# A change to a kernel

A Trainium2 kernel in Tile. Each change is traced through the code before it is run; then its result is given, and at the end why.

## The inputs

From the reference program:

~~~python
D_MODEL = 2048
BATCH = 1
SEQ = 256
DEPTH = 2
GRID_W = 64
CTX_LEN = 256
MIX = D_MODEL
N_MIXERS = 4
BR = MIX // N_MIXERS
S5_GSIZE = 16
S5_GROUPS = BR // S5_GSIZE
S5_STATE = 64
HY_ORDER = 2
HY_EMB = 33
HY_BANDS = (HY_EMB - 1) // 2
HY_FFN = 64
HY_SHORT = 3
HY_FAST_DECAY = 0.3
HY_SLOW_DECAY = 1.5
HY_TARGET = 1e-2
RET_HEADS = 4
RET_DK = BR // RET_HEADS
RET_DV = BR // RET_HEADS
RET_CHUNK = 128
GLA_HEADS = 4
GLA_KW = BR // 2
GLA_DK = GLA_KW // GLA_HEADS
GLA_DV = BR // GLA_HEADS
GLA_LR = 16
GLA_TAU = 16.0
GLA_CHUNK = 64
ROPE_BASE = 10000.0
EPS = 1e-6
SEGMENTS = (
    ('s5_u', BR), ('s5_g', BR),
    ('hy_x', 3 * BR), ('hy_g', BR),
    ('ret_q', RET_HEADS * RET_DK), ('ret_k', RET_HEADS * RET_DK), ('ret_v', BR), ('ret_g', BR),
    ('gla_q', GLA_KW), ('gla_k', GLA_KW), ('gla_v', BR), ('gla_lr', 2 * GLA_LR), ('gla_g', BR),
)
SEG_NAMES = tuple(name for name, _ in SEGMENTS)
IN_W = sum(size for _, size in SEGMENTS)
F32 = jnp.float32
~~~

The reference program's inputs, by name, type and shape:

~~~text
x: float32 [1, 256, 2048]
c: float32 [1, 2048]
ctx: float32 [1, 256, 2048]
c_ctx: float32 [2048]
norm_w: float32 [2, 2048]
ada_w: float32 [2, 2048, 6144]
ada_b: float32 [2, 6144]
w_in: float32 [2, 2048, 6688]
w_out: float32 [2, 2048, 2048]
s5_a_re: float32 [2, 2, 32, 64]
s5_a_im: float32 [2, 2, 32, 64]
s5_log_dt: float32 [2, 2, 32]
s5_b_re: float32 [2, 2, 32, 64, 16]
s5_b_im: float32 [2, 2, 32, 64, 16]
s5_c_re: float32 [2, 2, 32, 16, 64]
s5_c_im: float32 [2, 2, 32, 16, 64]
s5_d: float32 [2, 512]
s5_glu_w: float32 [2, 512, 512]
s5_glu_b: float32 [2, 512]
hy_conv_w: float32 [2, 3, 1536]
hy_conv_b: float32 [2, 1536]
hy_w1: float32 [2, 33, 64]
hy_b1: float32 [2, 64]
hy_f1: float32 [2, 64]
hy_w2: float32 [2, 64, 64]
hy_b2: float32 [2, 64]
hy_f2: float32 [2, 64]
hy_w3: float32 [2, 64, 64]
hy_b3: float32 [2, 64]
hy_f3: float32 [2, 64]
hy_w4: float32 [2, 64, 2048]
hy_bias: float32 [2, 2, 512]
ret_norm_w: float32 [2, 512]
gla_gate_w: float32 [2, 2, 16, 256]
gla_gate_b: float32 [2, 2, 256]
gla_norm_w: float32 [2, 512]
final_norm_w: float32 [2048]
~~~

## The kernel

This version passes the check below. Parts that the changes do not touch are left out, as marked.

~~~python
import math
from contextlib import ExitStack
import numpy as np
import concourse.bass as bass
import concourse.tile as tile
from concourse import mybir
from concourse._compat import with_exitstack
F32 = mybir.dt.float32
F32R = mybir.dt.float32r
I32 = mybir.dt.int32
AF = mybir.ActivationFunctionType
OP = mybir.AluOpType
PSUM = bass.MemoryType.PSUM
DRAM = bass.MemoryType.DRAM
D = 2048
KT = D // 128
IN_W = 6688
LC = 256
T = 512
OFF = {'s5_u': 0, 's5_g': 512, 'hy_x': 1024, 'hy_g': 2560, 'ret_q': 3072, 'ret_k': 3584, 'ret_v': 4096,
       'ret_g': 4608, 'gla_q': 5120, 'gla_k': 5376, 'gla_v': 5632, 'gla_lr': 6144, 'gla_g': 6176}
EPS = 1e-6
MAGIC = 12582912.0
# ... lines 24 to 28 left out
PI = float(np.nextafter(np.float32(math.pi), np.float32(0)))
# ... lines 30 to 38 left out
    cs, cd = np.cos(a) + np.sin(a), np.cos(a) - np.sin(a)
# ... lines 40 to 52 left out
    wp = 2.0 * math.pi * np.arange(256, dtype=f8)[:, None] / 256
# ... lines 54 to 71 left out
    ac = pos[:, None] * (10000.0 ** (-np.arange(64, dtype=f8) / 64))
    ang = np.concatenate([ac, al], 0).T
    c['rope'] = np.stack([np.concatenate([np.cos(ang)] * 2, 0), np.concatenate([-np.sin(ang), np.sin(ang)], 0)], 1)
    sm = np.ones((128, 512))
# ... lines 76 to 87 left out
STAGES = (0, 1, 2, 4, 6, 8)
GRP, GRP0 = 4, 4
ENG = {'p': 'pp', 'm': 'pv', 'v': 'vv'}
HOW = 'tvtvtvtv'
CS = 4
QS = 0
EV = 'ss'
POOLW = 4
ELENG0 = 'pv'
ELF = 9
EG = (3, 9)
MARK = lambda label: None
LAST = ['']
def mark(label):
    LAST[0] = label
    MARK(label)
class Net:
    def __init__(self, ctx, tc, I, C):
        self.tc, self.nc, self.I, self.C = tc, tc.nc, I, C
        nc = tc.nc
        self.kp = ctx.enter_context(tc.tile_pool(name="kp", bufs=1))
        self.sm = ctx.enter_context(tc.tile_pool(name="sm", bufs=2))
        self.tp = ctx.enter_context(tc.tile_pool(name="tp", bufs=2))
        self.ps = ctx.enter_context(tc.tile_pool(name="ps", bufs=4, space=PSUM))
        self.dr = ctx.enter_context(tc.tile_pool(name="dr", bufs=2, space=DRAM))
        self.wp = ctx.enter_context(tc.tile_pool(name="wp", bufs=4))
        self.acp = ctx.enter_context(tc.tile_pool(name="acp", bufs=4))
        self.hp = ctx.enter_context(tc.tile_pool(name="hp", bufs=32))
        kp = self.kp
        self.K = {}
        t = kp.tile([128, 400], F32, name="c_kc")
        nc.scalar.dma_start(t, C['kc'])
        self.K.update(ident=t[:, :128], ones=t[:, 128:256], qidx=t[:, 256:320], mdiag=t[:, 320:336],
                      ones1=t[:, 336:400].rearrange("p (v m) -> p v m", v=2))
        self.eps = kp.tile([128, 1], F32, name="eps")
        nc.vector.memset(self.eps, EPS)
        self.hpi = kp.tile([128, 1], F32, name="hpi")
# ... lines 125 to 128 left out
        self.cur = 'A'
    def t2(self):
        return self.tp.tile([128, 512], F32, name="m" + self.cur, tag="m" + self.cur, bufs=NM[self.cur])
    def trt(self):
        return self.tp.tile([128, 512], F32, name="tr", tag="tr", bufs=NTR)
    def hs(self, dt=F32R):
        return self.hp.tile([128, 512], dt, name="hs", tag="hs", bufs=32)
    def const2(self, ap):
        t = self.t2()
        n = 1
        for d in ap.shape[1:]:
            n *= d
        v = t[:ap.shape[0], :n]
        if len(ap.shape) > 2:
            ap = ap.rearrange("p a b -> p (a b)")
        self.nc.scalar.dma_start(v, ap)
        return v
    def pm(self):
        return self.ps.tile([128, 512], F32, name="p" + self.cur, tag="p" + self.cur, bufs=2)
    def pj(self):
        return self.ps.tile([128, 512], F32, name="pj", tag="pj", bufs=3)
    def cp(self, out, in_, eng='s'):
        if eng == 's':
            self.nc.scalar.copy(out, in_)
        elif eng == 'v':
            self.nc.vector.tensor_copy(out, in_)
        else:
            self.nc.gpsimd.tensor_copy(out, in_)
    def tt(self, out, a, b, op, eng='v'):
        (self.nc.vector if eng == 'v' else self.nc.gpsimd).tensor_tensor(out, a, b, op=op)
    def mul(self, out, a, b, eng='v'):
        self.tt(out, a, b, OP.mult, eng)
    def add(self, out, a, b, eng='v'):
        self.tt(out, a, b, OP.add, eng)
    def sub(self, out, a, b, eng='v'):
        self.tt(out, a, b, OP.subtract, eng)
    def stt(self, out, in0, scalar, in1, op0=OP.mult, op1=OP.add):
        self.nc.vector.scalar_tensor_tensor(out, in0, scalar, in1, op0=op0, op1=op1)
    def mm(self, out, lhsT, rhs, start=True, stop=True):
        self.nc.tensor.matmul(out, lhsT, rhs, start=start, stop=stop)
    def tr(self, out, in_):
        p = in_.shape[0]
        self.nc.tensor.transpose(out, in_, self.K['ident'][:p, :p])
    def reduce_2pi(self, r, x, n):
        nc = self.nc
        nc.vector.tensor_scalar(n, x, 1.0 / (2 * math.pi), MAGIC, op0=OP.mult, op1=OP.add)
        nc.vector.tensor_scalar(n, n, MAGIC, None, op0=OP.subtract)
        self.stt(r, n, -C1, x)
        self.stt(r, n, -C2, r)
        self.stt(r, n, -C3, r)
        nc.vector.tensor_scalar(r, r, PI, -PI, op0=OP.min, op1=OP.max)
    def exp_acc(self, out, x, n, r, ni):
# ... lines 181 to 194 left out
        self.stt(out, out, 1.0, ni.bitcast(F32), op0=OP.add, op1=OP.mult)
    def rsqrt_mean(self, r, ss, n, c0=0, g=1):
        r, ss = (x.rearrange("p (g c) -> p g c", g=g)[:, :, c0:] for x in (r, ss))
        self.nc.scalar.activation(r, ss, AF.Sqrt, bias=self.eps[:r.shape[0]], scale=1.0 / n)
        self.nc.vector.reciprocal(r, r)
    VEC = {'norm_w': (0, 16), 'glu_b': (16, 4), 'conv_w': (20, 36), 'conv_b': (56, 12), 'hy_bias': (68, 8),
           'ret_norm': (76, 4), 'gla_norm': (80, 4), 'gate_b': (84, 4)}
    def vectors(self, i):
        nc, I = self.nc, self.I
# ... lines 204 to 212 left out
        v = self.sm.tile([128, 88], F32, name="vec")
        self.cp(v, p[:, :88], 'v')
        return v
    def gla(self, i, v, qd, kd_, vd, lrs, lat_only, y_cb):
        mark(f'gla{i}')
        nc, K = self.nc, self.K
# ... lines 219 to 232 left out
        lo = 256 if lat_only else 0
        gbo = self.VEC['gate_b'][0]
        for ct in range(2):
# ... lines 236 to 243 left out
            QS, KS, QI, SLOT = {}, {}, {}, {}
            for d in range(2):
# ... lines 246 to 271 left out
                dec = self.sm.tile([128, 8], F32, name="dec")
# ... lines 273 to 283 left out
                S = [self.t2(), self.t2()]
# ... lines 285 to 303 left out
            ss = self.sm.tile([128, 8], F32, name="gss")
# ... lines 305 to 337 left out
    def norm_part(self, po, o, ss):
        j = self.sm.tile([128, 128], F32, name="junk")
        self.nc.scalar.activation(j, po, AF.Square, accum_out=ss)
        self.cp(o, po)
    def norm_out(self, o, r, lo, h, y_cb):
        p = self.pm()
        for n, x in enumerate(o):
            self.nc.vector.tensor_scalar(x, x, r[:, n:n + 1], None, op0=OP.mult)
            self.tr(p[:, lo + n * 128:lo + (n + 1) * 128], x)
        y_cb(h, p)
    def ret(self, qd, kd, vd, lat_only, y_cb):
# ... lines 349 to 355 left out
        for h in range(4):
# ... lines 357 to 381 left out
            ss = self.sm.tile([128, 4], F32, name="rss")
# ... lines 383 to 401 left out
    def hy_filters(self, i):
        nc, I, K = self.nc, self.I, self.K
        mark(f'hyf{i}')
        sv = self.sm.tile([128, 6], F32, name="hyv", bufs=1)
# ... lines 406 to 428 left out
        return h
    def hy_kf(self, i, kfd):
        nc, I, K = self.nc, self.I, self.K
        mark(f'hykf{i}')
# ... lines 433 to 483 left out
    def hy_conv(self, v, ct, p, lat_only):
        nc = self.nc
        wo, bo = self.VEC['conv_w'][0], self.VEC['conv_b'][0]
        w = [v[:, wo + j * 12 + ct:wo + j * 12 + ct + 1] for j in range(3)]
        x = self.trt()
        n = 256 if lat_only else 512
        nc.scalar.activation(x[:, :n], p[:, :n], AF.Identity, bias=v[:, bo + ct:bo + ct + 1], scale=w[1])
        xs, pv = (a[:, :n].rearrange("p (s t) -> p s t", t=256) for a in (x, p))
        self.stt(xs[:, :, 1:], pv[:, :, :-1], w[0], xs[:, :, 1:])
        self.stt(xs[:, :, :-1], pv[:, :, 1:], w[2], xs[:, :, :-1])
        return x
    def hyena(self, i, v, kfd, xd, lat_only, y_cb):
        mark(f'hyena{i}')
        nc = self.nc
        ns = 1 if lat_only else 2
# ... lines 499 to 506 left out
        for o in range(2):
            for s in range(ns):
# ... lines 509 to 522 left out
                Y = {}
# ... lines 524 to 565 left out
    def cmul(self, orr, oi, ar, ai, br, bi, t1, t2, eng=('v', 'v')):
        e0, e1 = eng
        self.mul(orr, ar, br, e0)
        self.mul(t1, ai, bi, e0)
        self.sub(orr, orr, t1, e0)
        self.mul(oi, ar, bi, e1)
        self.mul(t2, ai, br, e1)
        self.add(oi, oi, t2, e1)
    def s5_params(self, i):
        mark(f's5par{i}')
        nc, I, K = self.nc, self.I, self.K
        P = {}
# ... lines 578 to 581 left out
        ld = self.sm.tile([32, 2], F32, name="s5ld", bufs=1)
# ... lines 583 to 589 left out
        a_re, a_im, dt, lam, mag, th, r, n, sn, cs, den, t1, co_re, co_im, nr, t8 = (sa[:, k] for k in range(16))
        prm = self.sm.tile([128, 2, 32], F32, name="s5prm", bufs=1)
# ... lines 592 to 605 left out
        nc.scalar.activation(cs, t1, AF.Sin, scale=-1.0, bias=self.hpi)
# ... lines 607 to 630 left out
        py, px = (self.t2().rearrange("p (r g t) -> p r g t", r=2, t=8) for _ in range(2))
        lo, hi = slice(0, 64), slice(64, 128)
# ... lines 633 to 638 left out
        P.update(px=px, py=py, ph=ph, rho=rho)
# ... lines 640 to 644 left out
        cbr = self.sm.tile([128, 33, 16], F32, name="cbr", bufs=1)
        cbi = self.sm.tile([128, 33, 16], F32, name="cbi", bufs=1)
# ... lines 647 to 653 left out
        dq = self.sm.tile([128, 8], F32, name="s5d", bufs=1)
# ... lines 655 to 674 left out
    def s5_gen(self, i, P, hb):
        mark(f's5gen{i}')
        nc, K = self.nc, self.K
# ... lines 678 to 716 left out
        kd = self.dr.tile([128, 240], F32, name="kd")
        nc.sync.dma_start(kd, kc[:, :240])
        M = self.t2()
# ... lines 720 to 731 left out
        ang, cs = t1[:, :256], t1[:, 256:]
# ... lines 733 to 738 left out
        nc.scalar.activation(cs, ang, AF.Sin, scale=-1.0, bias=self.hpi)
# ... lines 740 to 771 left out
        lo, hi = slice(0, 64), slice(64, 128)
# ... lines 773 to 778 left out
        py = self.pm()
        q0 = 32 if lat_only else 0
        nq = 64 - q0
# ... lines 782 to 795 left out
    def s5_store_u(self, ud):
        def f(ct, p):
            x = self.trt()
            self.cp(x.rearrange("p (t q) -> p t q", t=8)[:, ::-1], p.rearrange("p (q t) -> p t q", t=8))
            self.nc.sync.dma_start(ud[ct * 8:(ct + 1) * 8].rearrange("g (i t) q -> (g i) (t q)", t=8), x)
        return f
    def s5_mix(self, i, P, v, ud, lat_only, y_cb):
        nc, I = self.nc, self.I
        nq = 32 if lat_only else 64
        yd = self.dr.tile([32, 128, nq], F32, name=f"yd{i}", bufs=1)
        for b in range(4):
            U = self.t2()
            nc.sync.dma_start(U.rearrange("p (g q) -> p g q", g=8), ud[b * 8:(b + 1) * 8].rearrange("g p q -> p g q"))
            y = self.t2()
            for h in range(2):
                G = P.pop('G0', None) or self.s5_gen(i, P, 2 * b + h)
                self.s5_run(U[:, h * 256:(h + 1) * 256], G, lat_only, y[:, h * 4 * nq:(h + 1) * 4 * nq])
            nc.sync.dma_start(yd[b * 8:(b + 1) * 8].rearrange("g p q -> p g q"), y[:, :8 * nq].rearrange("p (g q) -> p g q", g=8))
        mark(f's5glu{i}')
        g = []
        n = 8 * nq
        gb = self.VEC['glu_b'][0]
        for ct in range(4):
            y = self.t2()
            nc.sync.dma_start(y[:, :n], yd[ct * 8:(ct + 1) * 8].rearrange("g (o t) q -> (g o) (t q)", t=8))
            nc.scalar.activation(y[:, :n], y[:, :n], AF.Gelu_apprx_tanh)
            g.append(y)
        w = []
        for k in range(4):
            x = self.t2()
            nc.sync.dma_start(x, I['s5_glu_w'][i, k * 128:(k + 1) * 128])
            w.append(x)
        for ct in range(4):
            p = self.pm()
            for k in range(4):
                self.mm(p[:, :n], w[k][:, ct * 128:(ct + 1) * 128], g[k][:, :n], start=k == 0, stop=k == 3)
            s = self.t2()
            nc.scalar.activation(s[:, :n], p[:, :n], AF.Sigmoid, bias=v[:, gb + ct:gb + ct + 1])
            o = self.t2()
            tq = lambda x: x[:, :n].rearrange("p (t q) -> p t q", t=8)
            self.mul(o[:, :n].rearrange("p (q t) -> p t q", t=8), tq(g[ct]), tq(s))
            y_cb(ct, o)
    def s5_test(self, i, v, u_src, lat_only, wo):
        ud = self.dr.tile([32, 128, 64], F32, name="ud")
        for ct in range(4):
# ... lines 841 to 843 left out
            self.s5_store_u(ud)(ct, p)
        def cb(ct, o):
            p = self.pm()
            lo = 256 if lat_only else 0
            self.cp(p[:, lo:], o[:, :512 - lo])
            wo(ct, p)
        P = self.s5_params(i)
        self.s5_mix(i, P, v, ud, lat_only, cb)
    def split(self, hi, lo, x, eng='v'):
        self.nc.scalar.copy(hi, x)
        self.sub(lo, x, hi.bitcast(F32), eng)
    def raw(self):
        return self.wp.tile([128, 2, 272], F32, name="raw", tag="raw", bufs=NRAW)
    def whl(self, tag):
        return self.wp.tile([128, 2, 272], F32R, name=tag, tag=tag, bufs=NHL)
    def wpart(self, src, r0, c0, w, step=True, keep=False):
        raw = self.raw()[:, :, :w]
        self.nc.sync.dma_start(raw, src[r0:r0 + 256, c0:c0 + w].rearrange("(k p) c -> p k c", p=128))
        if keep:
            hi, lo = (self.tp.tile([128, 2, 256], F32R, name="m" + t, tag="m" + t, bufs=NM[t])[:, :, :w] for t in 'AB')
        else:
            hi, lo = self.whl('whi')[:, :, :w], self.whl('wlo')[:, :, :w]
        self.nw += 1
        self.split(hi, lo, raw, 'g' if step and self.nw % POOLW == 0 else 'v')
        if step:
            self.due += self.rate
            n = int(self.due)
            self.due -= n
            self.step(n)
        return hi, lo
    def step(self, n=1):
        lab = LAST[0]
        for _ in range(n):
            next(self.bg, None)
        mark(lab)
    def proj_part(self, W, kq, c0, ps, t0, first, last, step=True):
        hi, lo = self.wpart(W, kq * 256, c0, 256, step)
        for j in range(2):
            cs = slice(j * 128, (j + 1) * 128)
            o = ps[j][:, t0:]
            for k in range(2):
                xh, xl = self.hh[kq * 2 + k][:, t0:], self.hl[kq * 2 + k][:, t0:]
                self.mm(o, hi[:, k, cs], xh, start=first and k == 0, stop=False)
                self.mm(o, hi[:, k, cs], xl, start=False, stop=False)
                self.mm(o, lo[:, k, cs], xh, start=False, stop=last and k == 1)
    def proj_t(self, W, c0, ncol, t0, cb, step=True):
        mark(f'pt{int(t0 > 0)}@{c0}')
        for a in range(0, ncol, 256):
            ps = [self.pj(), self.pj()]
            for kq in range(8):
                self.proj_part(W, kq, c0 + a, ps, t0, kq == 0, kq == 7, step)
            for j in range(2):
                cb(a // 128 + j, ps[j])
    def proj_wide(self, W, c0, cb, steps):
        mark(f'pw@{c0}')
        self.cur, cur = 'B', self.cur
        ps = [self.pj(), self.pj(), self.pm(), self.pm()]
        self.cur = cur
        for kq in range(8):
            for a in range(2):
                self.proj_part(W, kq, c0 + a * 256, ps[2 * a:2 * a + 2], 0, kq == 0, kq == 7, False)
                self.step(steps)
        for j in range(4):
            cb(j, ps[j])
    def proj_n(self, W, c0, w, toks, cb, banks=None, order=range(8), step=True, keep=False):
        mark(f'pn{len(toks)}@{c0}')
        per = 1 if keep else 512 // w
        banks = [b() for b in banks or [self.pj] * (-(-len(toks) // per))]
        parts = {}
        def part(nq):
            if nq not in parts:
                parts[nq] = self.wpart(W, order[nq] * 256, c0, w, step, keep)
            return parts[nq]
        def block(nq, n):
            hi, lo = part(nq)
            tk = slice(toks[n] * 128, (toks[n] + 1) * 128)
            o = banks[n // per][:, n % per * w:(n % per + 1) * w]
            for k in range(2):
                kk = order[nq] * 2 + k
                mm = lambda a, b, start, stop: self.nc.tensor.matmul(o, a, b, start=start, stop=stop, skip_group_check=per > 1)
                mm(self.hh[kk][:, tk], hi[:, k], nq == 0 and k == 0 and n % per == 0, False)
                mm(self.hh[kk][:, tk], lo[:, k], False, False)
                mm(self.hl[kk][:, tk], hi[:, k], False, nq == 7 and k == 1)
        out = lambda n: cb(toks[n], banks[n // per][:, n % per * w:(n % per + 1) * w])
        if keep:
            for n in range(len(toks)):
                for nq in range(8):
                    block(nq, n)
                out(n)
            return
        for nq in range(8):
            for n in range(len(toks)):
                block(nq, n)
        for n in range(len(toks)):
            out(n)
    def silu_c(self):
        nc = self.nc
        sc = self.kp.tile([128, KT, 32], F32, name="sc")
        nc.vector.memset(sc, 0.0)
        c2 = self.kp.tile([128, 2, KT], F32, name="c2")
        nc.sync.dma_start(c2[:, 0], self.I['c'].rearrange("b (p k) -> p (b k)", k=KT))
        nc.sync.dma_start(c2[:, 1], self.I['c_ctx'].rearrange("(p k) -> p k", k=KT))
        nc.scalar.activation(sc[:, :, 0:2], c2.rearrange("p v k -> p k v"), AF.Silu)
        self.sc = sc
    def ada(self, i, cols, n, group, done):
        nc = self.nc
        w = n // 2
        p = self.ps.tile([128, 512], F32, name="pa", tag="pa", bufs=1)[:, :w]
        src = self.I['ada_w'][i].rearrange("(p k) c -> p k c", k=KT)
        wl = min(n, 512)
        nk = 512 // wl
        loads = [(k, s, a) for k in range(0, KT, nk) for s in range(2) for a in range(0, n, wl)]
        todo = []
        for m, (k, s, a) in enumerate(loads):
            mark(f'ada{i}')
            x = self.raw().rearrange("p a b -> p (a b)")[:, :512].rearrange("p (k c) -> p k c", k=nk)
            nc.sync.dma_start(x, src[:, k:k + nk, cols[s] + a:cols[s] + a + wl])
            for dk in range(nk):
                for b in range(0, wl, w):
                    todo.append((2 * s + (a + b) // w, k + dk, x[:, dk, b:b + w]))
            if (m + 1) % group == 0:
                for j, kk, xx in todo:
                    self.mm(p[j * 32:(j + 1) * 32], self.sc[:, kk], xx, start=kk == 0, stop=kk == KT - 1)
                todo = []
            if m < len(loads) - 1:
                yield
        r = self.sm.tile([128, 256], F32, name="adr", bufs=1)[:, :w]
        self.cp(r, p)
        done(r)
        yield
    def ada_cols(self, r, adab, k0, m):
        n = r.shape[1] // 128
        p = self.ps.tile([128, 512], F32, name="pa", tag="pa", bufs=1)
        for s in range(n):
            self.tr(p[:, s * 128:(s + 1) * 128], r[:, s * 128:(s + 1) * 128])
        pv = p[:, :n * 128].rearrange("p (s j w) -> p j s w", s=n, w=32)
        for sec in range(2):
            b = adab[:, sec * 16 + k0:sec * 16 + k0 + 2 * n].rearrange("p (j s) -> p j s", s=n)[:, :, :, None].to_broadcast([128, 2, n, 2])
            mv = m[:, sec, k0:k0 + 2 * n].rearrange("p (j s) v -> p j s v", s=n)
            self.add(mv, pv[:, 2 * sec:2 * sec + 2, :, 0:2], b)
    def ada_feat(self, i, f0, n, m, adab, group=GRP):
        return self.ada(i, (f0, 2048 + f0), n, group, lambda r: self.ada_cols(r, adab, f0 // 128, m))
    def ada_el(self, i, cols, nv, done, eng):
        nc = self.nc
        src = self.I['ada_w'][i].rearrange("(p k) c -> p k c", k=KT)
        p = None
        todo, acc = [], {}
        def take():
            nonlocal p
            s, k, x = todo.pop(0)
            mark(f'ada{i}')
            for v in range(nv):
                if k == 0:
                    acc[s, v] = self.acp.tile([128, 512], F32, name="acc", tag="acc", bufs=NACC)
# ... lines 998 to 1007 left out
        def total(s):
            nonlocal p
            mark(f'ada{i}')
            if s == 0:
                p = self.ps.tile([128, 512], F32, name="pa", tag="pa", bufs=1)[:, :256]
            for v in range(nv):
                for a in range(2):
                    j = 2 * s + a
                    self.mm(p[j * 32:(j + 1) * 32], self.K['ones1'][:, v], acc[s, v][:, a * 256:(a + 1) * 256],
                            start=v == 0, stop=v == nv - 1)
        for s in range(2):
            for k in range(KT):
# ... lines 1020 to 1023 left out
                if len(todo) > ELAG:
                    take()
                if s == 1 and k == ELAG + TLAG - 1:
                    total(0)
                yield
        while todo:
            take()
        for _ in range(TLAG):
            yield
        total(1)
        r = self.sm.tile([128, 256], F32, name="adr", bufs=1)[:, :256]
        self.cp(r, p)
        done(r)
        yield
    def ada_feat_el(self, i, f0, m, adab, eng):
        return self.ada_el(i, (f0, 2048 + f0), 2, lambda r: self.ada_cols(r, adab, f0 // 128, m), eng)
    def ada_gate(self, i, how):
        def done(a):
            def f(r):
                self.nc.sync.dma_start(self.gd[i][:, a], r)
            return f
        for a in range(2):
            cols = (4096 + a * 1024, 4608 + a * 1024)
            yield from self.ada(i, cols, 512, GRP, done(a)) if how[a] == 't' else self.ada_el(i, cols, 2 - i, done(a), ENG[how[a]])
    def gate_row(self, i, v, j):
        nc = self.nc
        x, b = self.t2(), self.t2()
        for b_ in range(2):
            nc.sync.dma_start(x[:, b_ * 256:(b_ + 1) * 256], self.gd[i][(2 * (j % 2) + b_) * 32 + v, j // 2].partition_broadcast(128))
        nc.sync.dma_start(b, self.I['ada_b'][i, 4096 + j * 512:4096 + (j + 1) * 512].partition_broadcast(128))
        self.add(x, x, b, 'g')
        return x
    def adab_cols(self, i):
        rows = self.t2()[:48, :128]
        self.nc.gpsimd.dma_start(rows, self.I['ada_b'][i].rearrange("(n p) -> n p", p=128))
        p = self.pm()
        self.tr(p[:, :48], rows)
        b = self.sm.tile([128, 48], F32, name="adab")
        self.cp(b, p[:, :48], 'v')
        return b
    def sumsq(self, ss, n, x):
        j = self.trt()[:, :x.shape[1]]
        self.nc.scalar.activation(j, x, AF.Square, accum_out=ss[:, n:n + 1])
    def rstd(self, ss):
        nt = ss.shape[1]
        s = self.sm.tile([128, 4], F32, name="xs1")[:, :nt]
        self.nc.vector.reduce_sum(s, ss, axis=mybir.AxisListType.X)
        r = self.sm.tile([128, 4], F32, name="xrs")[:, :nt]
        self.rsqrt_mean(r, s, D)
        return r
    def rrow(self, rs):
        p = self.pm()
        for t in range(4):
            d = self.sm.tile([128, 128], F32, name="junk")
            self.nc.vector.tensor_scalar(d, self.K['ident'], rs[:, t:t + 1], None, op0=OP.mult)
            self.mm(p[:, t * 128:(t + 1) * 128], self.K['ones'], d)
        x = self.t2()
        self.cp(x, p)
        return x
    def warm_sqrt(self, ss):
        j = self.sm.tile([128, 1], F32, name="warm")
        self.nc.scalar.activation(j, ss[:, ss.shape[1] - 1, 6:7], AF.Sqrt, bias=self.eps, scale=1.0 / D)
    def make_h(self, k, x, m, vec, rrow):
        mark('makeh')
        nc = self.nc
        a = self.sm.tile([128, 2], F32, name="acol", bufs=4)
        self.stt(a, m[:, 1, k], 1.0, vec[:, k:k + 1].to_broadcast([128, 2]), op0=OP.add, op1=OP.mult)
        f = self.trt()
        halves = ((1, slice(0, 256)), (0, slice(256, 512)))
        for v, ts in halves:
            self.stt(f[:, ts], x[:, ts], a[:, v:v + 1], rrow[:, ts], op0=OP.mult, op1=OP.mult)
        hi, lo = self.hs(), self.hs()
        for v, ts in halves:
            b = m[:, 0, k, v:v + 1]
            nc.scalar.activation(hi[:, ts], f[:, ts], AF.Identity, bias=b)
            self.stt(lo[:, ts], f[:, ts], b, hi[:, ts].bitcast(F32), op0=OP.add, op1=OP.subtract)
        self.hh.append(hi)
        self.hl.append(lo)
    def y_put(self, lat):
        lo = 256 if lat else 0
        self.ys = self.dr.tile([16, 128, 512], F32, name="ys")
        def put(k, x):
            self.nc.sync.dma_start(self.ys[k, :, :512 - lo], x[:, :512 - lo])
        def y_from_psum(base):
            def f(h, p):
                x = self.t2()
                self.cp(x[:, lo:], p[:, lo:])
                put(base + h, x[:, lo:])
            return f
        return put, y_from_psum
    def spill(self, dst, t0, scale=None):
        def f(j, p):
            x = self.trt()
            if scale:
                self.nc.scalar.mul(x[:, t0:], p[:, t0:], scale)
            else:
                self.cp(x[:, t0:], p[:, t0:], EV[j % 2])
            self.nc.sync.dma_start(dst[j * 128:(j + 1) * 128, t0:], x[:, t0:])
        return f
    def spill_n(self, dst, c0, w):
        def f(t, p):
            x = self.trt()
            self.cp(x[:, :w], p[:, :w], EV[t % 2])
            self.nc.sync.dma_start(dst[t * 128:(t + 1) * 128, c0:c0 + w], x[:, :w])
        return f
    def dram(self, name, a, b):
        return self.dr.tile([a, b], F32, name=name)
    def qk_units(self, lat):
        lo = 256 if lat else 0
        self.ud, self.gq, self.gk = self.dr.tile([32, 128, 64], F32, name="ud"), self.dram("gq", 256, 512), self.dram("gk", 256, 512)
        self.rq, self.rk = self.dram("rq", 512, 512), self.dram("rk", 512, 512)
        return [('s5_u', 512, 0, self.s5_store_u(self.ud)), ('gla_q', 256, lo, self.spill(self.gq, lo, 0.125)),
                ('gla_k', 256, 0, self.spill(self.gk, 0)), ('ret_q', 512, lo, self.spill(self.rq, lo)),
                ('ret_k', 512, 0, self.spill(self.rk, 0))]
    def layer0_qk(self, xT, m, adab, vec, rrow, between):
        W = self.I['w_in'][0]
        units = [(OFF[n] + a, a // 128, cb) for n, w, _, cb in self.qk_units(False) for a in range(0, w, 256)]
        part = {}
        bounds = STAGES
        stage = lambda f: self.ada_feat(0, bounds[f] * 256, (bounds[f + 1] - bounds[f]) * 256, m, adab, 1 if f == 0 else GRP0) \
            if f < ELF else self.ada_feat_el(0, bounds[f] * 256, m, adab, ELENG0)
        for _ in stage(0):
            pass
        last = len(bounds) - 2
        for f in range(last + 1):
            kqs = range(bounds[f], bounds[f + 1])
            for k in range(2 * kqs[0], 2 * kqs[-1] + 2):
                self.make_h(k, xT[k], m, vec, rrow)
            steps = 0
            if f < last:
                self.bg = stage(f + 1)
                steps = (bounds[f + 2] - bounds[f + 1]) * 16 // (len(units) * len(kqs)) + 1
            between(f)
            for n, (c0, j0, cb) in enumerate(units):
                bank = self.pj if n % 2 == 0 else self.pm
                self.cur = 'B'
                ps = [bank(), bank()]
                mark(f'qk{f}')
                for kq in kqs:
                    self.proj_part(W, kq, c0, ps, 0, kq == kqs[0], kq == kqs[-1], False)
                    self.step(steps)
                for j in range(2):
                    if f == 0:
                        part[n, j] = self.t2()
                        self.cp(part[n, j], ps[j])
                    else:
                        self.add(part[n, j], part[n, j], ps[j])
                    if f == last:
                        cb(j0 + j, part[n, j])
            for _ in self.bg:
                pass
    def layer(self, i, vec, P, kfd, before_gates):
        nc, I = self.nc, self.I
        lat = i == 1
        W = I['w_in'][i]
        lo = 256 if lat else 0
        n = 512 - lo
        ctx_t = (0, 1, 2, 3)
        put, y_from_psum = self.y_put(lat)
        if lat:
            units = self.qk_units(lat)
            proj = lambda k: self.proj_t(W, OFF[units[k][0]], *units[k][1:], step=k >= QS)
            self.proj_wide(W, OFF[units[0][0]], units[0][3], 2)
        self.cur = 'A'
        self.s5_mix(i, P, vec, self.ud, lat, put)
        if lat:
            proj(1)
            proj(2)
        vd = self.dram("gv", 512, 512)
        lrs = {}
        def ev(t, p):
            x = self.trt()
            self.cp(x[:, :240], p[:, :240])
            nc.sync.dma_start(vd[t * 128:(t + 1) * 128, 272:], x[:, :240])
            x = self.sm.tile([128, 32], F32, name="lrn", bufs=4)
            self.cp(x, p[:, 240:272], 'v')
            lrs[t] = x
        self.cur = 'B'
        banks = [self.pj, self.pj, self.pj, self.pm]
        self.proj_n(W, OFF['gla_v'], 272, ctx_t, self.spill_n(vd, 0, 272), banks)
        self.proj_n(W, OFF['gla_v'] + 272, 272, ctx_t, ev, banks)
        self.gla(i, vec, self.gq, self.gk, vd, lrs, lat, y_from_psum(12))
        if lat:
            proj(3)
            proj(4)
        vd = self.dram("rv", 512, 512)
        for a in range(2):
            self.proj_n(W, OFF['ret_v'] + a * 256, 256, ctx_t, self.spill_n(vd, a * 256, 256))
        self.cur = 'A'
        self.ret(self.rq, self.rk, vd, lat, y_from_psum(8))
        xd = self.dram("hx", 1536, 512)
        def hx(j, p):
            x = self.hy_conv(vec, j, p[:, lo:], lat)
            nc.sync.dma_start(xd[j * 128:(j + 1) * 128, :n], x[:, :n])
        self.proj_t(W, OFF['hy_x'], 1536, lo, hx)
        sd = self.dr.tile([16, 128, 512], F32, name="sd")
        def silu(b):
            def f(j, p):
                x = self.trt()
                nc.scalar.activation(x[:, lo:], p[:, lo:], AF.Silu)
                nc.sync.dma_start(sd[b + j, :, :n], x[:, lo:])
            return f
        for j in GATED:
            self.proj_t(W, OFF[j], 512, lo, silu(GATES[j][0]))
        self.cur = 'B'
        self.hyena(i, vec, kfd, xd, lat, lambda ct, o: put(4 + ct, o))
        self.cur = 'A'
        before_gates()
        y = {}
        def gated(k, nv, s):
            o = y[k] = self.t2()
            o = o[:, :n]
            nc.sync.dma_start(o, self.ys[k, :, :n])
            if nv is None:
                self.mul(o, o, s)
            else:
                c = self.VEC[nv][0] + k % 4
                self.stt(o, o, vec[:, c:c + 1], s, op1=OP.mult)
        for j in GATED:
            b, nv = GATES[j]
            for k in range(b, b + 4):
                cur, self.cur = self.cur, 'B'
                s = self.t2()[:, :n]
                self.cur = cur
                nc.sync.dma_start(s, sd[k, :, :n])
                gated(k, nv, s)
        def gate(j):
            b, nv = GATES[j]
            def f(k, p):
                s = self.trt()
                nc.scalar.activation(s[:, :n], p[:, lo:], AF.Silu)
                gated(b + k, nv, s[:, :n])
            return f
        for j in ('s5_g', 'gla_g', 'ret_g', 'hy_g'):
            if j not in GATED:
                self.proj_t(W, OFF[j], 512, lo, gate(j))
        mark(f'ysplit{i}')
        self.hh, self.hl = [None] * 16, [None] * 16
        for k in (0, 1, 2, 3, 12, 13, 14, 15, 8, 9, 10, 11, 4, 5, 6, 7):
            hi, l_ = self.hs(), self.hs()
            self.split(hi[:, :n], l_[:, :n], y[k][:, :n])
            self.hh[k], self.hl[k] = hi, l_
    WKQ = (0, 1, 6, 7, 4, 5, 2, 3)
    def w_out(self, i, c, toks, t0, x, gt, ss, step=True, done=None):
        cs = slice(c % 2 * 256, (c % 2 + 1) * 256)
        mark(f'wout{i}')
        def res(t, p):
            xx = x(t, c // 2)[:, cs]
            j = self.trt()[:, :256]
            self.mul(j, p[:, :256], gt[1 if t + t0 < 2 else 0][:, cs])
            self.add(xx, xx, j, 'v' if c == 7 else 'g')
            self.sumsq(ss[:, t], c, xx)
            if done:
                done(t)
        self.proj_n(self.I['w_out'][i], c * 256, 256, toks, res, order=self.WKQ, step=step, keep=bool(done))
    def run(self, out):
        nc, I, tc = self.nc, self.I, self.tc
        self.gd = [self.dr.tile([128, 2, 256], F32, name=f"gd{i}", bufs=1) for i in range(2)]
        kfd = [self.dr.tile([2, 2, 2, 128, 512], F32, name=f"kfd{i}", bufs=1) for i in range(2)]
        x1d = self.dr.tile([256, 2048], F32, name="x1d", bufs=1)
        src = lambda t: I['ctx'][0, t * 128:(t + 1) * 128] if t < 2 else I['x'][0, (t - 2) * 128:(t - 1) * 128]
        self.silu_c()
        self.cur = 'B'
        rows = [[None] * 4 for _ in range(4)]
        for c in range(4):
            for t in range(4):
                rows[t][c] = self.t2()
                nc.sync.dma_start(rows[t][c], src(t)[:, c * 512:(c + 1) * 512])
        self.cur = 'A'
        vec, adab = [self.vectors(0)], [self.adab_cols(0)]
        m = [self.sm.tile([128, 2, 16, 2], F32, name=f"mod{i}", bufs=1) for i in range(2)]
        hk = self.hy_kf(0, kfd[0])
        ss = self.sm.tile([128, 4, 8], F32, name="xss")
        for c in range(4):
            for t in range(4):
                self.sumsq(ss[:, t], c, rows[t][c])
        rrow = self.rrow(self.rstd(ss[:, :, :4]))
        self.cur = 'B'
        xT = []
        for k in range(KT):
            p = self.pm()
            for t in range(4):
                self.tr(p[:, t * 128:(t + 1) * 128], rows[t][k // 4][:, (k % 4) * 128:(k % 4 + 1) * 128])
            x = self.hs(F32)
            self.cp(x, p, 's' if k % 2 else 'v')
            xT.append(x)
        self.hh, self.hl = [], []
        Ps = {}
        def between(f):
            self.cur = 'A'
            if f == 1:
                for _ in hk:
                    pass
            if f == 1:
                Ps[0] = self.s5_params(0)
            if f == EG[0]:
                Ps[0]['G0'] = self.s5_gen(0, Ps[0], 0)
        self.layer0_qk(xT, m[0], adab[0], vec[0], rrow, between)
        vec.append(self.vectors(1))
        adab.append(self.adab_cols(1))
        gm = self.kp.tile([128, 2, 64], I32, name="c_gmask")
        nc.scalar.dma_start(gm, self.C['gmask'])
        self.K['gmask'] = gm
        def background():
            yield from self.ada_gate(0, HOW[0:2])
            for q in range(4):
                h = HOW[2 + q]
                if h == 't':
                    yield from self.ada_feat(1, q * 512, 512, m[1], adab[1])
                else:
                    yield from self.ada_feat_el(1, q * 512, m[1], adab[1], ENG[h])
        self.bg = background()
        nxt = {}
        self.layer(0, vec[0], Ps[0], kfd[0], lambda: nxt.update({v: self.gate_row(0, v, 0) for v in (1, 0)}))
        x1, xT = {}, []
        def x0(t, c):
            if (t, c) not in x1:
                cur, self.cur = self.cur, 'B'
                x1[t, c] = self.t2()
                self.cur = cur
                nc.sync.dma_start(x1[t, c], src(t)[:, c * 512:(c + 1) * 512])
            return x1[t, c]
        ss = self.sm.tile([128, 4, 8], F32, name="xss")
        for c in range(8):
            self.cur = 'A'
            if c % 2 == 0:
                gt, nxt = nxt, {v: self.gate_row(0, v, c // 2 + 1) for v in (1, 0)} if c < 6 else None
            if c == 7:
                self.warm_sqrt(ss)
            self.w_out(0, c, range(4), 0, x0, gt, ss, c < CS)
            if c % 2:
                for t in (2, 3):
                    nc.sync.dma_start(x1d[(t - 2) * 128:(t - 1) * 128, c // 2 * 512:(c // 2 + 1) * 512], x1[t, c // 2])
            self.cur = 'B'
            for k in (2 * c, 2 * c + 1):
                p = self.pm()
                for t in range(4):
                    self.tr(p[:, t * 128:(t + 1) * 128], x1[t, k // 4][:, (k % 4) * 128:(k % 4 + 1) * 128])
                x = self.t2()
                self.cp(x, p, 's' if k % 2 else 'v')
                xT.append(x)
            self.cur = 'A'
            if c == 0:
                hk = self.hy_kf(1, kfd[1])
            if c < 3:
                next(hk)
            if c == 3:
                Ps[1] = self.s5_params(1)
            if c == EG[1]:
                Ps[1]['G0'] = self.s5_gen(1, Ps[1], 0)
        rrow = self.rrow(self.rstd(ss))
        self.hh, self.hl = [], []
        for k in range(KT):
            self.make_h(k, xT[k], m[1], vec[1], rrow)
        nxt = {}
        self.rate = RATE1
        for _ in self.bg:
            pass
        self.bg = self.ada_gate(1, HOW[6:8])
        self.layer(1, vec[1], Ps[1], kfd[1], lambda: nxt.update({0: self.gate_row(1, 0, 0)}))
        x2 = {}
        def xl(t, c):
            if (t, c) not in x2:
                cur, self.cur = self.cur, 'B'
                x2[t, c] = self.t2()
                self.cur = cur
                nc.sync.dma_start(x2[t, c], x1d[t * 128:(t + 1) * 128, c * 512:(c + 1) * 512])
            return x2[t, c]
        ss = self.sm.tile([128, 2, 8], F32, name="xs2")
        for c in range(8):
            if c == 7:
                self.warm_sqrt(ss)
            if c % 2 == 0:
                gt, nxt = nxt, {0: self.gate_row(1, 0, c // 2 + 1)} if c < 6 else None
                fw = self.t2()
                nc.scalar.dma_start(fw, I['final_norm_w'][c // 2 * 512:(c // 2 + 1) * 512].partition_broadcast(128))
            cs = slice(c % 2 * 256, (c % 2 + 1) * 256)
            def done(t):
                xx = x2[t, 3][:, cs]
                self.mul(xx, xx, fw[:, cs])
                mark('final')
                r = self.rstd(ss[:, t:t + 1])
                for q in range(4):
                    x = x2[t, q]
                    if t == 0:
                        nc.gpsimd.tensor_scalar(x, x, r, 0.0, op0=OP.mult, op1=OP.add)
                    elif q % 2:
                        nc.scalar.mul(x, x, r)
                    else:
                        nc.vector.tensor_scalar(x, x, r, None, op0=OP.mult)
                    (nc.scalar if q % 2 and t else nc.sync).dma_start(out[0, t * 128:(t + 1) * 128, q * 512:(q + 1) * 512], x)
            self.w_out(1, c, range(2), 2, xl, gt, ss, c < 6, done if c == 7 else None)
            if c < 7:
                for t in range(2):
                    xx = x2[t, c // 2][:, cs]
                    self.mul(xx, xx, fw[:, cs], 'g')
@with_exitstack
def tile_kernel(ctx: ExitStack, tc: tile.TileContext, I, C, out):
    N = Net(ctx, tc, I, C)
    N.run(out)
NM = {'A': 18, 'B': 18}
NTR, NRAW, NHL = 4, 9, 6
GATES = {'s5_g': (0, None), 'gla_g': (12, 'gla_norm'), 'ret_g': (8, 'ret_norm'), 'hy_g': (4, None)}
GATED = ('s5_g',)
ELAG = 2
NACC, TLAG, NPRD = 2, 1, 1
RATE, RATE1 = 1.2, 1.2
def kernel(**inputs):
    import concourse.bacc as _bacc
    from concourse.bass_utils import run_bass_kernel_spmd as _run
    nc = _bacc.Bacc("TRN2", target_bir_lowering=False, num_devices=1)
    arrays, I, C = {}, {}, {}
    for pre, src, dst in (("in_", inputs, I), ("const_", constants(), C)):
        for name, a in src.items():
            a = np.ascontiguousarray(a)
            arrays[f"{pre}{name}_dram"] = a
            dst[name] = nc.dram_tensor(f"{pre}{name}_dram", a.shape, mybir.dt.from_np(a.dtype), kind="ExternalInput").ap()
    out = nc.dram_tensor("out_0_dram", (1, 256, D), F32, kind="ExternalOutput").ap()
# ... lines 1442 to 1446 left out
~~~

## The check

Each version is built for the chip and then run in the instruction-level simulator with its race detector on. The run must end, and the outputs must be finite and agree with the reference within bounds. A version can fail by a data race, a semaphore race, a deadlock, NaN or inf, wrong values, a read of memory that it has not written, or a refusal by the build. The simulator fills memory that was never written with NaN and refuses most reads of bytes that still belong to an earlier tile. Tile gives a tile its slot at its first write; tiles of one tag take their slots in the order in which the code first writes them, while other ready work may be reordered; a deadlock over slots is found when the kernel is built. The race detector takes semaphore waits and drains, with what follows from them, as order. Queue order serves between TensorE's matmuls and transposes, except in the row-tile case below; on another engine it does not order a compute instruction's write after an earlier compute instruction's read, whatever the distance. It also counts as data races, when nothing orders them, two engines on one PSUM bank and 32-partition quadrant, reads included; two matmuls from different row tiles of one tiling mode into one bank and quadrant; and two Pool instructions in which different Q7 cores both read or both write the same 16 partitions, the cores being counted from each operand's start partition. A wait on an engine's compute instruction covers its earlier compute instructions. Most reads of SBUF or PSUM bytes last written under another tensor's name are refused, padding included.

## Change 1, to the kernel above

~~~diff
--- before.py
+++ after.py
@@ -894,25 +894,46 @@
                 self.proj_part(W, kq, c0 + a, ps, t0, kq == 0, kq == 7, step)
             for j in range(2):
                 cb(a // 128 + j, ps[j])
-    def proj_wide(self, W, c0, cb, steps):
+    def proj_wide(self, W, c0, cb, steps, before):
         mark(f'pw@{c0}')
         self.cur, cur = 'B', self.cur
         ps = [self.pj(), self.pj(), self.pm(), self.pm()]
         self.cur = cur
         for kq in range(8):
+            before(kq)
             for a in range(2):
                 self.proj_part(W, kq, c0 + a * 256, ps[2 * a:2 * a + 2], 0, kq == 0, kq == 7, False)
                 self.step(steps)
         for j in range(4):
             cb(j, ps[j])
-    def proj_n(self, W, c0, w, toks, cb, banks=None, order=range(8), step=True, keep=False):
+    def proj_lat(self, W, units, steps, before):
+        mark('plat')
+        ps = [self.pj() for _ in units]
+        for kq in range(8):
+            before(kq)
+            for (c0, j0, cb), p in zip(units, ps):
+                hi, lo = self.wpart(W, kq * 256, c0, 256, False)
+                for j in range(2):
+                    cs = slice(j * 128, (j + 1) * 128)
+                    o = p[:, j * 256:(j + 1) * 256]
+                    mm = lambda a, b, start, stop: self.nc.tensor.matmul(o, a, b, start=start, stop=stop, skip_group_check=True)
+                    for k in range(2):
+                        xh, xl = self.hh[kq * 2 + k][:, 256:], self.hl[kq * 2 + k][:, 256:]
+                        mm(hi[:, k, cs], xh, kq == 0 and k == 0 and j == 0, False)
+                        mm(hi[:, k, cs], xl, False, False)
+                        mm(lo[:, k, cs], xh, False, kq == 7 and k == 1)
+                self.step(steps)
+        for (c0, j0, cb), p in zip(units, ps):
+            for j in range(2):
+                cb(j0 + j, p[:, j * 256:(j + 1) * 256])
+    def proj_n(self, W, c0, w, toks, cb, banks=None, order=range(8), step=True, keep=False, half=None):
         mark(f'pn{len(toks)}@{c0}')
         per = 1 if keep else 512 // w
         banks = [b() for b in banks or [self.pj] * (-(-len(toks) // per))]
         parts = {}
         def part(nq):
             if nq not in parts:
-                parts[nq] = self.wpart(W, order[nq] * 256, c0, w, step, keep)
+                parts[nq] = self.wpart(W, order[nq] * 256, c0, w, step, keep or half is not None and nq < 2)
             return parts[nq]
         def block(nq, n):
             hi, lo = part(nq)
@@ -931,11 +952,15 @@
                     block(nq, n)
                 out(n)
             return
-        for nq in range(8):
-            for n in range(len(toks)):
-                block(nq, n)
-        for n in range(len(toks)):
-            out(n)
+        groups = [range(len(toks))] if half is None else [range(0, 2), range(2, 4)]
+        for ns in groups:
+            for nq in range(8):
+                for n in ns:
+                    block(nq, n)
+            for n in ns:
+                out(n)
+            if half:
+                half(ns[0] // 2)
     def silu_c(self):
         nc = self.nc
         sc = self.kp.tile([128, KT, 32], F32, name="sc")
@@ -1080,6 +1105,30 @@
         x = self.t2()
         self.cp(x, p)
         return x
+    def rrow_part(self, x, ts, rs):
+        n = ts.stop - ts.start
+        p = self.pm()
+        for t in range(n // 128):
+            d = self.sm.tile([128, 128], F32, name="junk")
+            self.nc.vector.tensor_scalar(d, self.K['ident'], rs[:, t:t + 1], None, op0=OP.mult)
+            self.mm(p[:, t * 128:(t + 1) * 128], self.K['ones'], d)
+        self.cp(x[:, ts], p[:, :n])
+    def acols(self, m, vec):
+        a = self.sm.tile([128, 16, 2], F32, name="acols", bufs=1)
+        self.stt(a, m[:, 1], 1.0, vec[:, 0:16, None].to_broadcast([128, 16, 2]), op0=OP.add, op1=OP.mult)
+        return a
+    def make_h_part(self, k, x, m, acols, rrow, v, ts):
+        mark('makeh')
+        f = self.trt()
+        f = f[:, ts]
+        self.stt(f, x[:, ts], acols[:, k, v:v + 1], rrow[:, ts], op0=OP.mult, op1=OP.mult)
+        if len(self.hh) <= k:
+            self.hh.append(self.hs())
+            self.hl.append(self.hs())
+        hi, lo = self.hh[k][:, ts], self.hl[k][:, ts]
+        b = m[:, 0, k, v:v + 1]
+        self.nc.scalar.activation(hi, f, AF.Identity, bias=b)
+        self.stt(lo, f, b, hi.bitcast(F32), op0=OP.add, op1=OP.subtract)
     def warm_sqrt(self, ss):
         j = self.sm.tile([128, 1], F32, name="warm")
         self.nc.scalar.activation(j, ss[:, ss.shape[1] - 1, 6:7], AF.Sqrt, bias=self.eps, scale=1.0 / D)
@@ -1114,10 +1163,11 @@
     def spill(self, dst, t0, scale=None):
         def f(j, p):
             x = self.trt()
+            p = p[:, p.shape[1] - (512 - t0):]
             if scale:
-                self.nc.scalar.mul(x[:, t0:], p[:, t0:], scale)
+                self.nc.scalar.mul(x[:, t0:], p, scale)
             else:
-                self.cp(x[:, t0:], p[:, t0:], EV[j % 2])
+                self.cp(x[:, t0:], p, EV[j % 2])
             self.nc.sync.dma_start(dst[j * 128:(j + 1) * 128, t0:], x[:, t0:])
         return f
     def spill_n(self, dst, c0, w):
@@ -1172,7 +1222,7 @@
                         cb(j0 + j, part[n, j])
             for _ in self.bg:
                 pass
-    def layer(self, i, vec, P, kfd, before_gates):
+    def layer(self, i, vec, P, kfd, before_gates, before_lat=None, before_ctx=None):
         nc, I = self.nc, self.I
         lat = i == 1
         W = I['w_in'][i]
@@ -1183,11 +1233,12 @@
         if lat:
             units = self.qk_units(lat)
             proj = lambda k: self.proj_t(W, OFF[units[k][0]], *units[k][1:], step=k >= QS)
-            self.proj_wide(W, OFF[units[0][0]], units[0][3], 2)
+            self.proj_lat(W, [(OFF[units[n][0]] + a, a // 128, units[n][3]) for n in (1, 3) for a in range(0, units[n][1], 256)],
+                          0, before_lat)
+            self.proj_wide(W, OFF[units[0][0]], units[0][3], 2, before_ctx)
         self.cur = 'A'
         self.s5_mix(i, P, vec, self.ud, lat, put)
         if lat:
-            proj(1)
             proj(2)
         vd = self.dram("gv", 512, 512)
         lrs = {}
@@ -1204,7 +1255,6 @@
         self.proj_n(W, OFF['gla_v'] + 272, 272, ctx_t, ev, banks)
         self.gla(i, vec, self.gq, self.gk, vd, lrs, lat, y_from_psum(12))
         if lat:
-            proj(3)
             proj(4)
         vd = self.dram("rv", 512, 512)
         for a in range(2):
@@ -1264,7 +1314,7 @@
             self.split(hi[:, :n], l_[:, :n], y[k][:, :n])
             self.hh[k], self.hl[k] = hi, l_
     WKQ = (0, 1, 6, 7, 4, 5, 2, 3)
-    def w_out(self, i, c, toks, t0, x, gt, ss, step=True, done=None):
+    def w_out(self, i, c, toks, t0, x, gt, ss, step=True, done=None, half=None):
         cs = slice(c % 2 * 256, (c % 2 + 1) * 256)
         mark(f'wout{i}')
         def res(t, p):
@@ -1275,7 +1325,7 @@
             self.sumsq(ss[:, t], c, xx)
             if done:
                 done(t)
-        self.proj_n(self.I['w_out'][i], c * 256, 256, toks, res, order=self.WKQ, step=step, keep=bool(done))
+        self.proj_n(self.I['w_out'][i], c * 256, 256, toks, res, order=self.WKQ, step=step, keep=bool(done), half=half)
     def run(self, out):
         nc, I, tc = self.nc, self.I, self.tc
         self.gd = [self.dr.tile([128, 2, 256], F32, name=f"gd{i}", bufs=1) for i in range(2)]
@@ -1350,6 +1400,7 @@
                 gt, nxt = nxt, {v: self.gate_row(0, v, c // 2 + 1) for v in (1, 0)} if c < 6 else None
             if c == 7:
                 self.warm_sqrt(ss)
+                break
             self.w_out(0, c, range(4), 0, x0, gt, ss, c < CS)
             if c % 2:
                 for t in (2, 3):
@@ -1371,16 +1422,39 @@
                 Ps[1] = self.s5_params(1)
             if c == EG[1]:
                 Ps[1]['G0'] = self.s5_gen(1, Ps[1], 0)
-        rrow = self.rrow(self.rstd(ss))
+        sl = (slice(256, 512), slice(0, 256))
+        self.cur = 'A'
+        rrow = self.t2()
+        ac = self.acols(m[1], vec[1])
+        def half(h):
+            toks = (2, 3) if h == 0 else (0, 1)
+            if h == 0:
+                for t in toks:
+                    nc.sync.dma_start(x1d[(t - 2) * 128:(t - 1) * 128, 1536:2048], x1[t, 3])
+            self.cur = 'B'
+            for k in (14, 15):
+                p = self.pm()
+                for n, t in enumerate(toks):
+                    self.tr(p[:, n * 128:(n + 1) * 128], x1[t, 3][:, (k % 4) * 128:(k % 4 + 1) * 128])
+                if h == 0:
+                    xT.append(self.t2())
+                self.cp(xT[k][:, sl[h]], p[:, :256], 's' if k % 2 else 'v')
+            self.rrow_part(rrow, sl[h], self.rstd(ss[:, toks[0]:toks[1] + 1]))
+            self.cur = 'A'
+        self.w_out(0, 7, (2, 3, 0, 1), 0, x0, gt, ss, False, half=half)
         self.hh, self.hl = [], []
-        for k in range(KT):
-            self.make_h(k, xT[k], m[1], vec[1], rrow)
+        def before(h):
+            def f(kq):
+                for k in (2 * kq, 2 * kq + 1):
+                    self.make_h_part(k, xT[k], m[1], ac, rrow, 1 - h, sl[h])
+            return f
         nxt = {}
         self.rate = RATE1
         for _ in self.bg:
             pass
         self.bg = self.ada_gate(1, HOW[6:8])
-        self.layer(1, vec[1], Ps[1], kfd[1], lambda: nxt.update({0: self.gate_row(1, 0, 0)}))
+        self.layer(1, vec[1], Ps[1], kfd[1], lambda: nxt.update({0: self.gate_row(1, 0, 0)}),
+                   before(0), before(1))
         x2 = {}
         def xl(t, c):
             if (t, c) not in x2:
~~~

### Trace

1. Hunks, in order.
 - `proj_wide` gains `before(kq)`.
 - `proj_lat` is new: one `pj` bank per unit, with two 256-column halves in each bank.
 - `proj_n` gains `half`: two token groups, and `wpart(..., keep or half is not None and nq < 2)`, which touches tags `mA`, `mB`, `whi`, `wlo`.
 - `rrow_part`, `acols` (tag `acols`, bufs=1) and `make_h_part` (tags `tr`, `hs`) are new.
 - `spill` slices `p` by its own width.
 - `layer` runs gla_q and ret_q in `proj_lat` and drops `proj(1)` and `proj(3)`.
 - `w_out` forwards `half`.
 - `run` breaks out of the loop at c == 7, then does chunk 7 with `half`, which makes xT 14 and 15 and the row statistics.
 - `make_h` for layer 1 moves into the `before` callbacks.

2. `proj_lat` banks. `units` for n in (1, 3) gives gla_q (256, one entry) and ret_q (512, two entries): three `pj` tiles with `bufs=3`. The first matmul at kq=0, k=0, j=0 has start true. For j=1 the start is false, into columns 256:512 of the same bank. The Trainium skill's PSUM page says a start clears the bits of the whole bank, and a later matmul without it overwrites where bits are clear, so j=1 overwrites at kq=0 and accumulates afterwards. At kq=7, k=1 both halves stop. This closes.

3. `spill` with a 256-wide `p` and t0=256: `p.shape[1] - (512 - t0)` = 0, so all of `p` is taken. With 512 wide and t0=256 it starts at 256; with t0=0 it starts at 0. Layer 0's callers are unchanged in effect. This closes.

4. `make_h_part` and the hs tag. For k = 0..15 each creates one hi and one lo: 32 tiles, `bufs=32`. The old 32 belong to layer 0's split and are last read by chunk 7's matmuls, which come before. `before(0)` (latent) writes 256:512 with v=0, and `before(1)` writes 0:256 with v=1, each ahead of the matmuls of that kq. `proj_lat` reads only 256:, and `proj_wide` reads all columns after both halves exist. This closes.

5. Does `acols` read `m[1]` before the background has written it? It is emitted before `for _ in self.bg: pass`. The `background` yields: 't' entries are 32 each (16 k × 2 s loads), 'v' entries about 34; three of each give about 198. Stepped `wpart` calls in layer 0: gla_v 16, ret_v 16, hy_x 48, s5_g 16, three other gates 48, `w_out` c<4 32, in all 176; at 1.2 that is about 211. The line that sets `rate` first is left out; if it is `RATE`, the generator is finished. Not a finding.

6. `proj_n` with `half`: toks (2, 3, 0, 1), per = 2, banks 0 and 1. Group 0 uses n = 0, 1 in bank 0 with the start at n=0; group 1 uses bank 1. `parts` keeps all eight weight pairs for the second group. nq 2..7 are six `whi` and six `wlo`, with NHL = 6: exactly enough. nq 0 and 1 go through the `keep` branch: `(self.tp.tile([128, 2, 256], F32R, name="m" + t, tag="m" + t, bufs=NM[t]) ... for t in 'AB')`, so hi takes a slot of `mA` and lo a slot of `mB`. `self.cur` plays no part.

7. Question: does `mB` have two free slots when chunk 7 begins? `NM = {'A': 18, 'B': 18}`. The users of `mB` in this loop are `x0`, which sets `self.cur = 'B'` and makes `x1[t, c]`, and the xT tiles, made after `self.cur = 'B'` by `x = self.t2()`.
 - c=0: x1[0..3, 0] = 4, xT 0, 1: 6 live.
 - c=1: xT 2, 3; the transposes of k=2, 3 and the x1d stores are the last readers of x1[., 0]. Live after: 4 xT.
 - c=2: x1[., 1] = 4, xT 4, 5: 10. c=3: xT 6, 7, then x1[., 1] ends: 8.
 - c=5: after xT 10, 11 and the end of x1[., 2]: 12.
 - c=6: x1[0..3, 3] = 4 (c // 2 = 3), xT 12, 13: 12 + 4 + 2 = 18.
 All 18 slots are held as chunk 7 begins.

8. Can any of the 18 be released before the lo part of nq=0 is written? xT 0..13 are read by `make_h_part` in layer 1, which needs `rrow`, written by `rrow_part` inside `half`, after chunk 7's results. x1[., 3] are read by `xx = x(t, c // 2)[:, cs]` in chunk 7's `res`, and then by the transposes of k=14, 15 in `half`. `res` reads the banks of `proj_n`, whose accumulation begins with `block(0, 0)`, which takes `part(0)` and multiplies by `lo`. So lo(0) waits for a slot, every slot waits for a reader that follows chunk 7's matmuls, and those matmuls wait for lo(0): a cycle.

9. Test against the earlier code, which also passes 18 with xT 14. There xT 14 is the 19th live tile, first written by the copy after its transposes. The holders x1[., 3] end with the transposes of k=15, which go to the second `pB` bank and do not need xT 14. So the slots come free without a cycle. In the new version the extra demand comes at chunk 7's start instead, before the last readers of x1[., 3], so the same escape is absent.

10. Could a different order avoid it? Tiles of one tag are first written in code order: xT 13, lo(0), lo(1), xT 14, xT 15. No reordering frees an xT early, since its consumer depends on `rrow`. Writing lo(0) ahead of xT 12 or 13 would not help either: the holders live across chunk 7's results number 18 in any order. The left-out part of `hy_kf` and the s5 routines could only add demand.

11. The remaining places, briefly. In `half(1)`, the copy writes xT[k][:, 0:256] while `half(0)` wrote 256:512, under one tile; `rrow` is filled likewise. `rstd(ss[:, 2:4])` gives two columns, and `rs[:, t:t + 1]` is indexed with 0 and 1: legal. `acols` works on [128, 16, 2] operands, all SBUF, on VectorE.

12. Weighing: steps 2 to 6 and 11 close; the slot cycle of steps 7 and 8 holds on every schedule and is met while Tile allocates slots, before any simulation. The forecast is a deadlock over `mB`, found at the build.

Verdict before the run: it deadlocks (chance of passing: 4 in 100).

### Result

The version deadlocked.

~~~text
DeadlockException: Deadlock detected!
Tile whi_12137 (needed by I-12139, InstTensorCopy from kernel.py::853) is waiting for a slot of tag 'whi' (without tag= or offset=, a tile's tag is its name) of pool 'wp' (bufs=6); all of that tag's slots are held by whi_11846, whi_11864, whi_11882, whi_11900, whi_11918, whi_11936.
Tile raw_12285 (needed by I-12286, InstDMACopy from kernel.py::861) is waiting for a slot of tag 'raw' (without tag= or offset=, a tile's tag is its name) of pool 'wp' (bufs=9); all of that tag's slots are held by raw_11808, raw_11826, raw_12135, raw_12153, raw_12171, raw_12201, raw_12219, raw_12237, raw_12267.
Tile mB_11811 (needed by I-11813, InstTensorTensor from kernel.py::158) is waiting for a slot of tag 'mB' (without tag= or offset=, a tile's tag is its name) of pool 'tp' (bufs=18); all of that tag's slots are held by mB_10044, mB_10051, mB_10438, mB_10445, mB_10774, mB_10781, mB_11230, mB_11237, mB_11508, mB_11515, mB_11759, mB_11766, mB_11773, mB_11780, mB_11792, mB_11799, mB_9653, mB_9660.
If the tiles on a line above must be live at the same time, raise bufs= for their tag or give some of them another tag.
  line 1516, in kernel: with tile.TileContext(nc, schedule_with_timeline_sim=True) as tc:
~~~

## Trying a fix

Steps 7 and 8 found it: mB_11811 is the `lo` of nq=0, and the 18 holders listed for tag `mB` are fourteen xT and four x1 tiles. The `whi` and `raw` lines follow from it. The repair must take both early `lo` tiles from slots not held across chunk 7, those of `mA`.

~~~diff
--- before.py
+++ after.py
@@ -861,5 +861,5 @@
         self.nc.sync.dma_start(raw, src[r0:r0 + 256, c0:c0 + w].rearrange("(k p) c -> p k c", p=128))
         if keep:
-            hi, lo = (self.tp.tile([128, 2, 256], F32R, name="m" + t, tag="m" + t, bufs=NM[t])[:, :, :w] for t in 'AB')
+            hi, lo = (self.tp.tile([128, 2, 256], F32R, name="m" + t, tag="m" + t, bufs=NM[t])[:, :, :w] for t in keep)
         else:
             hi, lo = self.whl('whi')[:, :, :w], self.whl('wlo')[:, :, :w]
@@ -934,5 +934,6 @@
         def part(nq):
             if nq not in parts:
-                parts[nq] = self.wpart(W, order[nq] * 256, c0, w, step, keep or half is not None and nq < 2)
+                tags = 'AB' if keep else 'AA' if half is not None and nq < 2 else ''
+                parts[nq] = self.wpart(W, order[nq] * 256, c0, w, step, tags)
             return parts[nq]
         def block(nq, n):
~~~

Chunk 7 then asks `mB` for nothing before its results. xT 14 and 15 can take the slots of x1[2, 3] and x1[3, 3], whose last readers, the x1d stores and the transposes of `half(0)`, need neither tile. `mA` must hold four weight tiles beside two gate rows, the s5 tables and `rrow`; left-out lines of `s5_params` may hold more, but 18 slots likely suffice. A fault in the untried layer 1 callbacks could still appear. Chance of passing: 87 in 100.

The patched version gave wrong values.

~~~text
output 0 (1, 256, 2048): relative error 9.361e-01 (under 2e-2 is asked for); farthest at (0, 186, 943): -94.55571746826172 for 151.0082550048828
~~~

### A second try, on top of the first

The slot deadlock is gone, and a fault it hid shows: all values finite, but relative error 9.361e-01. The old `make_h` pairs v=1 with `slice(0, 256)`, the context, and v=0 with `slice(256, 512)`, the latent tokens; `silu_c` puts `c` in column 0 and `c_ctx` in column 1. The change has `sl = (slice(256, 512), slice(0, 256))` and passes `1 - h`. So `before(0)` gives the latent half v=1 and `before(1)` gives the context half v=0: both `acols[:, k, v:v + 1]` and the shift `b` are swapped throughout layer 1, against step 4's reading. The repair must make v agree with the slice, so `h` is passed. `half` uses `sl[h]` with matching tokens and needs no change.

~~~diff
--- before.py
+++ after.py
@@ -1448,5 +1448,5 @@
             def f(kq):
                 for k in (2 * kq, 2 * kq + 1):
-                    self.make_h_part(k, xT[k], m[1], ac, rrow, 1 - h, sl[h])
+                    self.make_h_part(k, xT[k], m[1], ac, rrow, h, sl[h])
             return f
         nxt = {}
~~~

With `h`, the latent half takes column 0 and the context half column 1, as `make_h` did. Slots, dependencies and instruction counts stay as in the version that has just run to its end, so no new deadlock or race should appear. The token groups, the `rrow` halves, the transposes of k=14, 15, the `spill` offsets and the `proj_lat` columns agree with the old code on recount. What remains is a second value fault behind this one. Chance of passing: 95 in 100.

The patched version passed the check.

The pass confirms both edits together: the first run had already shown the slot cycle gone, and `h` in place of `1 - h` brought the values within bounds. Both faults are cured, with no order added and no part of the change given up; the price is two more `mA` slots while chunk 7 runs. The first try's "must" is too strict about `mA`: slots of another tag that are not held across chunk 7, or a larger `bufs=` as the message suggests, would also break the cycle if the memory allows. How many `mA` slots were spare is not shown, since `s5_params` is partly left out. No further place to mend shows. The patched version was not run on a chip.

## Why change 1 failed

Two rules decide the case. The first is Tile's slot rule, with the count from the message: a tag has `bufs` slots, and one comes free only after its holder's last access, here its last reader. While all slots are held, a tile needed by work that every holder's last reader waits for can never be written. Before the change, chunk 7 took its weights from `whi` and `wlo`, block by block, and `split` freed each `raw`; nothing that the matmuls needed came from `mB`. Keeping all eight blocks for the second token group is what brought `mB` in.

The second comes from the code: the columns of `m` and of `acols` mean what `silu_c` put there, `c` in column 0 and `c_ctx` in column 1. Every slice of the tokens must be modulated with its own column. The old `halves` tuple held column and slice together, so they could not drift apart. The callbacks derive them separately from `h`, and `sl` lists the latent half first. A swapped column breaks no dependency, so only the comparison with the reference could find it.

On a chip. The build stops while the instructions are being ordered, so no program exists and nothing reaches a chip.

The trace in hindsight. The decisive steps are 7 and 8, and both hold.

Step 4 is false where it says that `before(0)` "writes 256:512 with v=0". The code passes `1 - h`, so it gave v=1 to the latent columns. The wrong values of the first try are this fault, which the deadlock had hidden; passing `h` removed them. Step 12's "steps 2 to 6 and 11 close" repeats the error.

Step 10 is false in "number 18 in any order". With both low parts ahead of xT 12 and 13, the holders are 12 + 4 = 16, and two more fit. Only the rule that tiles of one tag are first written in code order excludes that.

Step 5's closing leans on an initial `rate` that is not printed. The patched version passes with `acols` left where it was, so the read of `m[1]` was sound.

To carry over. When a change places a new tile in an existing tag, add up the tag's live tiles at that tile's first write and, if they already fill its slots, check that some holder's last reader does not depend on the new tile. When a callback replaces a loop over halves, check each index passed against the old pairing.
